# Top-k masked attention with meta tokens, then a gated feed-forward layer

A Trainium2 kernel in Tile, and a series of changes to it. Each change is traced through the code, then its result is given.

The kernel computes one transformer block for 512 tokens and 16 meta tokens: index scores pick 128 keys per query, 16 attention heads run under that mask, and two layer norms surround a gated feed-forward part. TensorE multiplies operands split into a rounded half and a remainder in F32R; ScalarE makes the rounded halves and the exponentials, VectorE and GpSimd the remainders, masks and sums. Generators such as `between`, `pair` and `top_steps` interleave projections, value blocks and the top-k search with one another and with the loops over heads. SBUF tiles rotate through tags (`u`, `kq`, `lg`, `q`) and the eight PSUM banks through `mm`, `S`, `pt` and `av`. A tile gets its slot at its first write, and the framework's semaphores here order the readers of a tile against its writers.

## The inputs

The reference program's inputs, by name, type and shape:

~~~text
x: float32 [1, 512, 1024]
meta_tokens: float32 [16, 1024]
rel_bias: float32 [32, 16]
w_in_attn: float32 [1, 1024, 3656]
w_o_attn: float32 [1, 1024, 1024]
w_pw1: float32 [0, 1024, 2048]
b_pw1: float32 [0, 2048]
w_dw: float32 [0, 31, 1024]
b_dw: float32 [0, 1024]
conv_ln_g: float32 [0, 1024]
conv_ln_b: float32 [0, 1024]
w_pw2: float32 [0, 1024, 1024]
b_pw2: float32 [0, 1024]
ln1_g: float32 [1, 1024]
ln1_b: float32 [1, 1024]
ffn_w_gate: float32 [1, 1024, 2816]
ffn_w_up: float32 [1, 1024, 2816]
ffn_w_down: float32 [1, 2816, 1024]
ln2_g: float32 [1, 1024]
ln2_b: float32 [1, 1024]
~~~

## The kernel

This version passes the check below.

~~~python
import math
from contextlib import ExitStack
import numpy as np
import concourse.bass as bass
import concourse.tile as tile
from concourse import mybir
from concourse._compat import with_exitstack
from concourse.masks import make_identity
F32 = mybir.dt.float32
F32R = mybir.dt.float32r
AF = mybir.ActivationFunctionType
ALU = mybir.AluOpType
PSUM = bass.MemoryType.PSUM
P = 128
D = 1024
T = 528
NM = 16
S = 512
NB = 4
KT = D // P
H = 16
HD = 64
NI = 8
DFF = 2816
NF = DFF // P
TOPK = 128
LN_EPS = 1e-5
ALPHA = 2.0 ** 0.25
IDX_SCALE = 8 ** -0.5 * 64 ** -0.5
BIG = 1e30
NONCAUSAL = -3.0e38
TAKEN = -3.3e38
W = [144 + 128 * b for b in range(NB)]
UNIT = 528
TAGS = {"mm": ("mm", 2), "S": ("S", 3), "pt": ("pt", 2), "av": ("av", 1)}
UNITS = {"u": 28, "kq": 14}
LGW, LGN = 1600, 2
LG_AT = {0: 0, 3: 272, 1: 800, 2: 1072}
META = (0, 3, 1, 2)
CHUNKS = (3,3,3)
NQ = 8
AHEAD = 2
BY_POOL = 3
SHARE = 640
WARM = 8
PIECES = 2
BESIDE = (0,0,1,1,1,1,1,1)
SKEW = 0
TOP_V, TOP_M, TOP_P = (4.8,1.0,0.6)
FILL0 = (5.3,4.0)
FILL = (2.3,2.0,1.3)
LATER = (2.4,1.4)
FEW = 4
SHARE1 = 128
SHARE2 = (256,256,0,256)
LATE = 3
LATER_K = 4
TAIL = 4
REGIONS = [(1, 0, 0, 0, 272), (3, 0, 272, 0, 240), (0, 1, 0, 0, 144), (3, 1, 144, 240, 288), (2, 2, 0, 0, 400)]
BANK_W = [512, 432, 400]
class Logits:
    def __init__(self, x):
        self.x = x
    def at(self, b, lo, hi):
        return self.x[:, LG_AT[b] + lo : LG_AT[b] + hi]
    def blk(self, b):
        return self.at(b, 0, W[b])
    def meta(self):
        rows = self.x.rearrange("p (r c) -> p r c", r=2)[:, :, :544]
        return rows.rearrange("p r (s c) -> p r s c", s=2)[:, :, :, :NM]
class Rows:
    PLACE = {0: (0, 0), 1: (0, 144), 2: (1, 0), 3: (2, 0)}
    WIDTH = [416, 400, 528]
    def __init__(self, unit, name, tag="u"):
        self.t = [unit(f"{name}{i}", tag=tag) for i in range(3)]
    def at(self, b, lo, hi):
        i, off = self.PLACE[b]
        return self.t[i][:, off + lo : off + hi]
    def blk(self, b):
        return self.at(b, 0, W[b])
@with_exitstack
def trunk(ctx, tc, a, out):
    nc = tc.nc
    const = ctx.enter_context(tc.tile_pool(name="const", bufs=1))
    wp = ctx.enter_context(tc.tile_pool(name="wp", bufs=1))
    qp = ctx.enter_context(tc.tile_pool(name="qp", bufs=1))
    up = ctx.enter_context(tc.tile_pool(name="up", bufs=1))
    sm = ctx.enter_context(tc.tile_pool(name="sm", bufs=1))
    ps = ctx.enter_context(tc.tile_pool(name="ps", bufs=1, space=PSUM))
    dp = ctx.enter_context(tc.tile_pool(name="dp", bufs=1, space=bass.MemoryType.DRAM))
    def unit(name, dt=F32, tag="u"):
        return up.tile([P, UNIT], dt, name=name, tag=tag, bufs=UNITS[tag])
    def wide(name, dt=F32):
        return up.tile([P, LGW], dt, name=name, tag="lg", bufs=LGN)
    thirds = []
    def third(name, dt=F32):
        if not thirds or thirds[-1][1] == 3 or thirds[-1][2] != dt:
            thirds.append([wide(name, dt), 0, dt])
        x, i, _ = thirds[-1]
        thirds[-1][1] += 1
        return x[:, i * UNIT : (i + 1) * UNIT]
    def quad(name, n, dt=F32R):
        return qp.tile([P, 4 * UNIT], dt, name=name, tag="q", bufs=NQ)[:, : 4 * n].rearrange("p (j n) -> p j n", j=4)
    def bank(name, tag):
        tag, n = TAGS[tag]
        return ps.tile([P, 512], F32, name=name, tag=tag, bufs=n)
    def small(name, n, bufs=4, dt=F32):
        return sm.tile([P, n], dt, name=name, tag=f"sm{n}", bufs=bufs)
    def act_copy(o, i, scale=1.0):
        nc.scalar.activation(o, i, AF.Copy, scale=scale)
    def sub(eng, o, x, y):
        eng.tensor_tensor(out=o, in0=x, in1=y.bitcast(F32), op=ALU.subtract)
    def raw(name):
        return wp.tile([P, 1056], F32, name=name, tag="wraw", bufs=CHUNKS[0])
    def parted(hi, lo, x, eng):
        act_copy(hi, x)
        sub(eng, lo, x, hi)
    ENG = {"v": nc.vector, "p": nc.gpsimd}
    groups = [
        [("wkw", a["wkw"], 8 * 72, "v")] + [(f"wqi{i}", a["wqi"][i], 1024, "v") for i in range(4)],
        [(f"w{c}{i}", a[f"w{c}"][i], 1024, "p" if i < BY_POOL else "v") for i in range(8) for c in "qk"]
        + [(f"wo{c}", a["wo4"][0, c], 1024, "v") for c in range(4)]
        + [(f"wr{c}", a["wo4"][1, c], 1024, "v") for c in range(4)],
        [(f"w{c}{f}", a[f"w{c}"][f], 1024, e) for f in range(NF) for c, e in (("g", "v" if f else "p"), ("u", "p"))]
        + [(f"wd{th}_{f}", a["wd"][f], 1024, "v") for th in range(2) for f in range(NF - TAIL)],
    ]
    where = {c[0]: (g, i) for g in groups for i, c in enumerate(g)}
    loaded, split, owed = {}, {}, []
    def load(group, i):
        if i < len(group):
            nm, src, n, _ = group[i]
            if nm not in loaded:
                loaded[nm] = raw(f"r_{nm}")[:, :n]
                nc.sync.dma_start(loaded[nm], src)
    def cut(group, i, late=False):
        if i < len(group):
            nm, _, n, eng = group[i]
            if nm not in split:
                load(group, i)
                hi = wp.tile([P, 1024], F32R, name=f"h_{nm}", tag="whi", bufs=CHUNKS[1])[:, :n]
                lo = wp.tile([P, 1024], F32R, name=f"l_{nm}", tag="wlo", bufs=CHUNKS[2])[:, :n]
                act_copy(hi, loaded[nm])
                split[nm] = (hi, lo)
                if late:
                    for e, c0, c1 in ((nc.vector, 0, SHARE), (nc.gpsimd, SHARE, n)):
                        owed.append((e, lo[:, c0:c1], loaded[nm][:, c0:c1], hi[:, c0:c1]))
                else:
                    sub(ENG[eng], lo, loaded[nm], hi)
    def settle(*engs):
        for x in [x for x in owed if not engs or x[0] in engs]:
            sub(*x)
            owed.remove(x)
    def chunk(name):
        group, i = where[name]
        if name not in split:
            cut(group, i)
        settle()
        return split[name]
    def ahead(name, late=False):
        group, i = where[name]
        cut(group, i + 1, late)
        for j in range(2, AHEAD + 2):
            load(group, i + j)
    def rows_load(name, src, tag="u"):
        x = [unit(f"{name}r{k}", tag=tag)[:, :512] for k in range(KT)]
        for k in range(KT):
            nc.sync.dma_start(x[k], src[k])
        return x
    def rows_cut(name, x, k, eng):
        hi, lo = (unit(f"{name}{c}{k}", F32R)[:, :512] for c in "hl")
        parted(hi, lo, x[k], eng)
        return hi, lo
    ctx.enter_context(tc.manual_schedule())
    g_in, g_qk, g_ff = groups
    pieces = {}
    def piece_load(i, z):
        nm, src, n, _ = g_in[i]
        if z == 0:
            pieces[i] = raw(f"r_{nm}")[:, :n]
        n //= PIECES
        nc.sync.dma_start(pieces[i][:, z * n : z * n + n], src[:, z * n : z * n + n])
    def piece_cut(i, z):
        nm, _, n, _ = g_in[i]
        if z == 0:
            split[nm] = [wp.tile([P, 1024], F32R, name=f"{c}_{nm}", tag=f"w{t}", bufs=CHUNKS[j])[:, :n]
                         for j, c, t in ((1, "h", "hi"), (2, "l", "lo"))]
            loaded[nm] = pieces[i]
        n //= PIECES
        parted(*(x[:, z * n : z * n + n] for x in (*split[nm], pieces[i])), nc.vector)
    hq = [(quad(f"hTh{q}", T), quad(f"hTl{q}", T), quad(f"hTr{q}", T, F32)) for q in range(2)]
    hc = [tuple(x[:, k % 4] for x in hq[k // 4]) for k in range(KT)]
    for k in range(KT):
        z, new = k * PIECES // KT, k * PIECES % KT == 0
        if new:
            piece_load(0, z)
        nc.sync.dma_start(hc[k][2], a["hT"][k])
        if new:
            piece_load(1, z)
    hTh, hTl = ([hq[k // 4][i][:, k % 4] for k in range(KT)] for i in range(2))
    ident = const.tile([P, P], F32, name="ident")
    make_identity(nc, ident)
    diag = const.tile([P, NB], F32, name="diag")
    nc.gpsimd.memset(diag, 0.0)
    for g, b in enumerate(META):
        nc.gpsimd.memset(diag[32 * g : 32 * g + 32, b : b + 1], 1.0)
    half_neg = const.tile([P, 1], F32, name="half_neg")
    nc.gpsimd.memset(half_neg, -0.5)
    hm = const.tile([P, KT, 48], F32R, name="hm")
    nc.gpsimd.memset(hm.bitcast(F32), 0.0)
    def mm3(o, terms):
        for i, (lh, ll, rh, rl) in enumerate(terms):
            nc.tensor.matmul(o, lh, rh, start=i == 0, stop=False)
            nc.tensor.matmul(o, lh, rl, start=False, stop=False)
            nc.tensor.matmul(o, ll, rh, start=False, stop=i == KT - 1)
            yield
    def run(steps):
        for _ in steps:
            pass
    def keys(pk, t0, t1, *heads):
        rows = [pk[64 * j : 64 * j + 64, : t1 - t0] for j in range(2)]
        for x, ka in zip(rows, heads):
            act_copy(ka[0:64, t0:t1], x)
        for x, ka in zip(rows, heads):
            sub(nc.vector, ka[64:128, t0:t1], x, ka[0:64, t0:t1])
    def swapped(ka, name):
        kb = unit(name, F32R, "kq")
        nc.sync.dma_start(kb[0:64, :].bitcast(F32), ka[64:128, :].bitcast(F32))
        nc.sync.dma_start(kb[64:128, :].bitcast(F32), ka[0:64, :].bitcast(F32))
        return kb
    def scores(q2, ka, kb, name):
        banks = [bank(f"{name}S{i}", "S") for i in range(3)]
        for b, i, c, k0, n in REGIONS:
            o = banks[i][:, c : c + n]
            nc.tensor.matmul(o, q2[:, b * P : (b + 1) * P], ka[:, k0 : k0 + n], start=True, stop=False)
            nc.tensor.matmul(o, q2[:, b * P : (b + 1) * P], kb[:, k0 : k0 + n], start=False, stop=True)
        return banks
    HALF = ((0, 264), (264, 528))
    def queries(pq, scale, names):
        rows = [pq[64 * j : 64 * j + 64, :] for j in range(2)]
        q2 = [unit(name, F32R, "kq") for name in names]
        for x, q in zip(rows, q2):
            act_copy(q[0:64, :S], x, scale=scale)
        for x, q in zip(rows, q2):
            if scale == 1.0:
                sub(nc.vector, q[64:128, :S], x, q[0:64, :S])
            else:
                nc.vector.scalar_tensor_tensor(
                    q[64:128, :S], x, scale, q[0:64, :S].bitcast(F32), op0=ALU.mult, op1=ALU.subtract
                )
        return q2
    def project(name, n0, n1, o):
        wh, wl = chunk(name)
        return mm3(
            o, [(wh[:, k * P : (k + 1) * P], wl[:, k * P : (k + 1) * P], hTh[k][:, n0:n1], hTl[k][:, n0:n1]) for k in range(KT)]
        )
    def index_queries(i):
        pq = bank(f"p_qi{i}", "mm")
        yield from project(f"wqi{i}", NM, T, pq)
        qi[2 * i : 2 * i + 2] = queries(pq, 1.0, [f"qi{2 * i + j}" for j in range(2)])
    qi = []
    first = index_queries(0)
    warm = bank("warm", "av")
    for _ in range(WARM):
        nc.tensor.matmul(warm[:48, : KT * 48], hm[:, 0, :], hm.rearrange("p k n -> p (k n)"), start=True, stop=True)
    piece_cut(0, 0)
    wh, wl = (x.rearrange("p (k n) -> p k n", k=KT) for x in split["wkw"])
    ki = unit("ki", F32R, "kq")
    wiT = unit("wiT")
    pk = [bank(f"pki{t0}", "S") for t0, _ in HALF]
    kw = [
        mm3(pk[i][:72, :264], [(wh[:, k, :], wl[:, k, :], hTh[k][:, t0:t1], hTl[k][:, t0:t1]) for k in range(KT)])
        for i, (t0, t1) in enumerate(HALF)
    ]
    for k in range(KT):
        z, new = k * PIECES // KT, k * PIECES % KT == 0
        if new and k:
            piece_cut(0, z)
        parted(*hc[k], nc.vector)
        for x in kw:
            next(x)
        if new:
            piece_cut(1, z)
        for _ in range(BESIDE[k]):
            next(first)
        if k == 0:
            load(g_in, 2)
    cut(g_in, 2)
    load(g_in, 3)
    for i, (t0, t1) in enumerate(HALF):
        act_copy(wiT[64:72, t0:t1], pk[i][64:72, :264], scale=IDX_SCALE)
        keys(pk[i], t0, t1, ki)
    kib = swapped(ki, "kib")
    load(g_in, 4)
    for q in range(2):
        for z in range(2):
            nc.gpsimd.tensor_copy(hm[:, 4 * q : 4 * q + 4, 32 * z : 32 * z + 16], hq[q][z][:, :, 0:16].bitcast(F32))
    wvr = rows_load("wv0", a["wv"][0])
    rel, oneh, rsb = (unit(n, tag="kq") for n in ("rel", "oneh", "rsb"))
    nc.sync.dma_start(rel[:32, :H], a["rel"])
    nc.sync.dma_start(oneh[:32, :384], a["onehot"])
    def bias_rows():
        pr = bank("pr", "av")
        nc.tensor.matmul(pr[:H, :384], rel[:32, :H], oneh[:32, :384], start=True, stop=True)
        act_copy(rsb[:H, :384], pr[:H, :384])
        rdram = dp.tile([H, 384], F32, name="rdram")
        nc.sync.dma_start(rdram, rsb[:H, :384])
        rbig = dp.tile([H, P, 384], F32, name="rbig")
        nc.sync.dma_start(rbig, rdram.rearrange("h (o c) -> h o c", o=1).to_broadcast([H, P, 384]))
        return rbig
    v2 = [quad(f"v{t}", 512) for t in range(NB)]
    v2v = [x.rearrange("p g (h d) -> p (g h) d", d=P) for x in v2]
    vmv = [None, None]
    def value_block(hf, t, wv, meanwhile=0.0):
        pv = bank(f"pv{hf}{t}", "pt")
        ts = slice(NM + P * t, NM + P * (t + 1))
        yield from mm3(pv, ((hTh[k][:, ts], hTl[k][:, ts], *wv[k]) for k in range(KT)))
        if meanwhile:
            top(meanwhile)
        pvv = pv.rearrange("p (h d) -> p h d", d=HD)
        dst = v2v[t][:, 8 * hf : 8 * hf + 8]
        act_copy(dst[:, :, 0:64], pvv)
        sub(nc.vector, dst[:, :, 64:128], pvv, dst[:, :, 0:64])
    again = []
    def repeat(r):
        for x in again:
            nc.sync.dma_start(x[r : 2 * r].bitcast(F32), x[0:r].bitcast(F32))
        if r == 64:
            again.clear()
    def value_meta(hf, wv):
        pm = bank(f"pm{hf}", "av")
        for k in range(KT):
            wh, wl = wv[k]
            nc.tensor.matmul(pm[:48, :], hm[:, k, :], wh, start=k == 0, stop=False)
            nc.tensor.matmul(pm[:48, :], hm[:, k, :], wl, start=False, stop=k == KT - 1)
            yield
        top(TOP_M)
        mt, ms = third(f"mt{hf}"), third(f"ms{hf}")
        act_copy(mt[0:16, :512], pm[32:48, :])
        nc.vector.tensor_tensor(out=ms[0:16, :512], in0=pm[0:16, :], in1=mt[0:16, :512], op=ALU.add)
        msv = ms[0:16, :512].rearrange("p (h d) -> p h d", d=HD)
        vmv[hf] = []
        for g in range(2):
            x = unit(f"vm{hf}{g}", F32R)[:, :512]
            src, dst = msv[:, 4 * g : 4 * g + 4, :], x[0:16].rearrange("p (h d) -> p h d", d=P)
            act_copy(dst[:, :, 0:64], src)
            nc.gpsimd.tensor_tensor(out=dst[:, :, 64:128], in0=src, in1=dst[:, :, 0:64].bitcast(F32), op=ALU.subtract)
            again.append(x)
            vmv[hf].append(x.rearrange("p (h d) -> p h d", d=P))
    score = Rows(unit, "score")
    wv = []
    cut(g_in, 3)
    run(first)
    def between():
        for i in range(1, 4):
            yield from index_queries(i)
        for t in range(2):
            yield from value_block(0, t, wv)
    fill = between()
    for h in range(NI):
        for _ in range(4 if h else 5):
            next(fill)
        banks = scores(qi[h], ki, kib, f"i{h}")
        if h == 0:
            pw = bank("pw", "av")
            for b in range(NB):
                nc.tensor.transpose(
                    pw[:, 8 * b : 8 * b + 8], wiT[64:72, NM + P * b : NM + P * (b + 1)], ident[64:72, 64:72]
                )
            wi = const.tile([P, NB * NI], F32, name="wi")
            nc.vector.tensor_copy(wi, pw[:, : NB * NI])
        relu = [third(f"relu{h}_{m}") for m in range(3)]
        for m in range(3):
            nc.scalar.activation(relu[m][:, : BANK_W[m]], banks[m][:, : BANK_W[m]], AF.Relu)
        if h == 3:
            rbig = bias_rows()
        if h == 0:
            cut(g_in, 4)
        if h >= 2:
            wv += [rows_cut("wv0", wvr, k, nc.gpsimd) for k in range(len(wv), min(KT, len(wv) + 2))]
        for b, m, c, k0, n in REGIONS:
            src, dst, w = relu[m][:, c : c + n], score.at(b, k0, k0 + n), wi[:, NI * b + h : NI * b + h + 1]
            if h == 0:
                nc.vector.tensor_scalar(dst, src, w, None, op0=ALU.mult)
            else:
                nc.vector.scalar_tensor_tensor(dst, src, w, dst, op0=ALU.mult, op1=ALU.add)
    def causal(rows, b, fill):
        d = rows.at(b, NM + P * b, NM + P * (b + 1))
        nc.gpsimd.affine_select(d, d, [[-1, P]], ALU.is_ge, fill, base=0, channel_multiplier=1)
    least = third("least")[:, : W[0]]
    mask = score
    bm = Rows(unit, "bm")
    def masked(b):
        if b:
            nc.vector.tensor_scalar(score.blk(b), score.blk(b), -3.2e38, BIG, op0=ALU.is_gt, op1=ALU.mult)
            nc.vector.tensor_copy(bm.at(b, 0, W[b] - 256), mask.at(b, 0, W[b] - 256))
        else:
            nc.vector.tensor_scalar(score.blk(0), least[:, ::-1], -3.2e38, BIG, op0=ALU.is_lt, op1=ALU.mult)
            causal(mask, 0, BIG)
    def top_steps():
        for b in range(NB):
            causal(score, b, NONCAUSAL)
        nc.vector.tensor_scalar(least, score.blk(0)[:, ::-1], -1.0, None, op0=ALU.mult)
        row = [score.blk(b) if b else least for b in range(NB)]
        first = [0] + [SKEW * (b - 1) for b in range(1, NB)]
        rounds = [(W[0] - TOPK) // 8] + [TOPK // 8] * 3
        for r in range(TOPK // 8 + first[-1]):
            blocks = [b for b in range(NB) if first[b] <= r < first[b] + rounds[b]]
            mx = {b: small(f"mx{r}_{b}", 8, bufs=8) for b in blocks}
            for b in blocks:
                nc.vector.max(mx[b], row[b])
                yield W[b] + 60
            for b in blocks:
                nc.vector.match_replace(row[b], mx[b], row[b], TAKEN)
                yield W[b] + 60
            for b in blocks:
                if r == first[b] + rounds[b] - 1:
                    masked(b)
                    yield W[b] + 60
    steps = top_steps()
    budget = [0.0]
    def top(us):
        budget[0] += 960 * us
        while budget[0] > 0:
            cost = next(steps, None)
            if cost is None:
                return
            budget[0] -= cost
    wvr = rows_load("wv1", a["wv"][1], "kq")
    load(g_qk, 0)
    load(g_qk, 1)
    top(TOP_V)
    run(fill)
    cut(g_qk, 0)
    wv0, wv = wv, []
    for t in (2, 3):
        run(value_block(0, t, wv0, TOP_V))
        wv += [rows_cut("wv1", wvr, k, nc.gpsimd) for k in range(2 * t - 4, 2 * t - 2)]
    cut(g_qk, 1)
    run(value_meta(0, wv0))
    Q2, KA, KB = {}, {}, {}
    using = [None]
    def pair(p):
        pq = bank(f"p_q{p}", "mm")
        steps = project(f"wq{p}", NM, T, pq)
        using[0] = f"wq{p}"
        if p < 2:
            ahead(f"wq{p}")
        for k, _ in enumerate(steps):
            if k < KT - 1:
                yield 0.65
        Q2[2 * p], Q2[2 * p + 1] = queries(pq, -0.125, [f"q{2 * p + j}" for j in range(2)])
        yield 0.65
        ka = [unit(f"ka{2 * p + j}", F32R, "kq") for j in range(2)]
        for i, (t0, t1) in enumerate(HALF):
            pk = bank(f"p_k{p}_{i}", "mm")
            steps = project(f"wk{p}", t0, t1, pk[:, :264])
            if i == 0:
                using[0] = f"wk{p}"
                if p < 2:
                    ahead(f"wk{p}")
            for k, _ in enumerate(steps):
                if k < KT - 1:
                    yield 0.33
            keys(pk, t0, t1, *ka)
            if i:
                for j in range(2):
                    KA[2 * p + j], KB[2 * p + j] = ka[j], swapped(ka[j], f"kb{2 * p + j}")
            yield 0.33
    def early(p):
        due = 0.0
        for cost in pair(p):
            due += cost
            if due > 2.6:
                top(TOP_P * due)
                due = 0.0
            if p == 0 and len(wv) < KT:
                wv.append(rows_cut("wv1", wvr, len(wv), nc.gpsimd))
    tzs = {}
    def bias_load(h):
        if h < H:
            tzs[h] = sm.tile([P, 256], F32, name=f"tz{h}", tag="tz", bufs=2)
            nc.sync.dma_start(
                tzs[h], bass.AP(tensor=rbig.tensor, offset=rbig.offset + h * P * 384 + 127, ap=[[383, P], [1, 256]])
            )
    def stream(late=True):
        group, i = g_qk, where[using[0]][1]
        n = sum(c[0] in split for c in group)
        if n < min(i + 3, where["wo3"][1]):
            cut(group, n, late)
            n += 1
        load(group, n)
        load(group, n + 1)
    early(0)
    for t in range(NB):
        if t < 3:
            repeat((16, 32, 64)[t])
        run(value_block(1, t, wv, TOP_V))
    run(value_meta(1, wv))
    bias_load(0)
    bias_load(1)
    repeat(16)
    early(1)
    ahead("wk1")
    repeat(32)
    cut(g_qk, where["wk2"][1])
    top(1000)
    repeat(64)
    att = [None] * 8
    def bias(h, order=(1, 0, 3, 2)):
        if h < H:
            for b in order:
                n = min(W[b], 256)
                nc.gpsimd.tensor_tensor(
                    out=bm.at(b, W[b] - n, W[b]), in0=mask.at(b, W[b] - n, W[b]), in1=tzs[h][:, 256 - n :], op=ALU.add
                )
    def logits(h, banks, order):
        lg, mn = Logits(wide(f"lg{h}")), small(f"mn{h}", 5)
        for i in order:
            b, m, c, k0, n = REGIONS[i]
            init = mn[:, 1:2] if k0 else 3e38
            nc.vector.tensor_tensor_reduce(
                out=lg.at(b, k0, k0 + n), in0=banks[m][:, c : c + n], in1=bm.at(b, k0, k0 + n),
                scale=1.0, scalar=init, op0=ALU.add, op1=ALU.min, accum_out=mn[:, i : i + 1],
            )
        return lg, mn, small(f"den{h}", 4)
    def exps(lg, mn, den, n):
        b, i = ((1, 0), (0, 2), (3, 3), (2, 4))[n]
        nc.scalar.activation(
            lg.blk(b), lg.blk(b), AF.Exp, bias=mn[:, i : i + 1], scale=-1.0, accum_out=den[:, b : b + 1]
        )
    def normalise(h, lg, den, blocks=range(NB)):
        b0, b1 = min(blocks), max(blocks) + 1
        rec = small(f"rec{h}", 4)
        nc.vector.reciprocal(rec[:, b0:b1], den[:, b0:b1])
        for b in blocks:
            nc.gpsimd.tensor_tensor(
                out=lg.blk(b), in0=lg.blk(b), in1=rec[:, b : b + 1].to_broadcast([P, W[b]]), op=ALU.mult
            )
    PLAN = [
        ([(0, b, b * P) for b in range(4)], 512),
        ([(1, b, (b - 1) * P) for b in (1, 2, 3)] + [(3, 3, 384)], 512),
        ([(2, b, (b - 2) * P) for b in (2, 3)], 256),
    ]
    parts, metas = {}, {}
    def meta_parts(h, lg):
        x = metas[h] = sm.tile([P, P], F32R, name=f"mh{h}", tag="mh", bufs=1)
        xv = x.rearrange("p (r s t j) -> p r s t j", r=2, s=2, t=2)
        act_copy(xv[:, :, :, 0, :], lg.meta())
        nc.vector.tensor_tensor(
            out=xv[:, :, :, 1, :], in0=lg.meta(), in1=xv[:, :, :, 0, :].bitcast(F32), op=ALU.subtract
        )
    def turn(h, lg, n):
        pieces, cols = PLAN[n]
        pt = bank(f"pt{h}_{n}", "pt")
        for j, b, c in pieces:
            nc.tensor.transpose(pt[:, c : c + P], lg.at(b, NM + j * P, NM + (j + 1) * P), ident)
        if n == 2:
            nc.tensor.transpose(pt[:, cols : cols + P], metas[h].bitcast(F32), ident)
        return pt
    def part(h, n, pt):
        pieces, cols = PLAN[n]
        hi = unit(f"pt{h}_{n}", F32R)
        lo = hi[:, 256:] if cols == 256 else unit(f"ptl{h}_{n}", F32R)
        act_copy(hi[:, :cols], pt[:, :cols])
        sub(nc.vector, lo[:, :cols], pt[:, :cols], hi[:, :cols])
        parts[h, n] = (hi[:, :cols], lo[:, :cols])
        if n == 2:
            x = unit(f"bd{h}", F32R)[:, :S]
            nc.vector.tensor_tensor(
                out=x.rearrange("p (b q) -> p b q", q=P),
                in0=pt[:, cols : cols + P].rearrange("p (o q) -> p o q", o=1).to_broadcast([P, NB, P]),
                in1=diag.rearrange("p (b o) -> p b o", o=1).to_broadcast([P, NB, P]),
                op=ALU.mult,
            )
            parts[h, 3] = (x,)
    def values(h):
        av = bank(f"av{h}", "av")
        uses = [(0, 0, 0, 512), (1, 1, 0, 384), (3, 1, 384, 128), (2, 2, 0, 256), (-1, 3, 0, 512)]
        for u, (j, n, c, w) in enumerate(uses):
            lhs = vmv[h // 8][h // 4 % 2][:, h % 4, :] if j < 0 else v2v[j][:, h, :]
            pr = parts[h, n]
            for z, x in enumerate(pr):
                nc.tensor.matmul(
                    av[:, 512 - w :], lhs, x[:, c : c + w],
                    start=u == 0 and z == 0, stop=u == 4 and z == len(pr) - 1,
                )
        if att[h // 2] is None:
            att[h // 2] = unit(f"att{h // 2}")
        tmp = unit(f"avt{h}")
        act_copy(tmp[0:64, :S], av[64:128, :])
        o = 64 * (h % 2)
        nc.vector.tensor_tensor(out=att[h // 2][o : o + 64, :S], in0=av[0:64, :], in1=tmp[0:64, :S], op=ALU.add)
    ready = [0]
    athq = []
    ath, atl = [], []
    def halves():
        p = len(ath)
        if p < FEW:
            hi, lo = (unit(f"at{c}{p}", F32R)[:, :S] for c in "hl")
        else:
            if not athq or p == 4:
                athq.append((quad(f"ath{p}", S), quad(f"atl{p}", S)))
            hi, lo = (x[:, p % 4] for x in athq[-1])
        act_copy(hi, att[p][:, :S])
        sub(nc.vector, lo, att[p][:, :S], hi)
        ath.append(hi)
        atl.append(lo)
    def projections():
        for p in range(2, 8):
            yield from pair(p)
        paired.append(True)
        yield from first_outputs()
    po = {}
    def out_terms(hf, k, b):
        bs = slice(b * P, (b + 1) * P)
        if hf == 0:
            wh, wl = (x[:, (k % 2) * 512 : (k % 2) * 512 + 512] for x in chunk(f"wo{k // 2}"))
        else:
            wh, wl = wo1[k]
        for i, (l, r) in enumerate(((ath[k], wh), (ath[k], wl), (atl[k], wh))):
            nc.tensor.matmul(po[hf, b], l[:, bs], r, start=k == 0 and i == 0, stop=k == KT - 1 and i == 2)
    def halved(most=8):
        n = KT if paired else FEW
        for _ in range(most):
            if len(ath) < min(n, ready[0] // 2):
                halves()
    def second_half(c):
        x = loaded[f"wr{c}"]
        if c % 2 == 0:
            woq.append(quad(f"woh{c}", 512))
        hi = woq[-1][:, 2 * (c % 2) : 2 * (c % 2) + 2]
        act_copy(hi.rearrange("p j n -> p (j n)"), x)
        for j in range(2):
            k = 2 * c + j
            lo = (third(f"wol{k}", F32R) if 2 <= k < 5 else unit(f"wol{k}", F32R, "kq" if k < 2 else "u"))[:, :512]
            sub((nc.gpsimd, nc.vector)[c % 2], lo, x[:, 512 * j : 512 * j + 512], hi[:, j])
            wo1.append((hi[:, j], lo))
        load(g_qk, where[f"wr{c}"][1] + 2)
    def first_outputs():
        for b in range(2):
            po[0, b] = bank(f"po0{b}", "mm")
        for k in range(6):
            if k % 2 == 0:
                using[0] = f"wo{k // 2}"
            while len(ath) <= k:
                yield None
            for b in range(2):
                out_terms(0, k, b)
                yield 0.65
        while not free:
            yield None
        for b in (2, 3):
            po[0, b] = bank(f"po0{b}", "S")
        po[1, 0] = bank("po10", "S")
        for k in range(6):
            for b in (2, 3):
                out_terms(0, k, b)
                yield 0.65
            if k == 1:
                cut(g_qk, where["wo3"][1], True)
                load(g_qk, where["wr1"][1])
            if k > 1:
                second_half(k - 2)
        for k in range(6):
            out_terms(1, k, 0)
            yield 0.65
            if k == 0:
                load(g_ff, 0)
                load(g_ff, 1)
            if k > 3:
                cut(g_ff, k - 4)
        for k in (6, 7):
            while len(ath) <= k:
                yield None
            for b in range(NB):
                out_terms(0, k, b)
                yield 0.65
                if k == 7:
                    residual(0, b)
    paired, free, wo1, woq = [], [], [], []
    y, gb1 = [], {}
    def broadcast(names, tiles):
        for n in names:
            for hf in range(2):
                t = tiles[n, hf] = unit(f"{n}_{hf}", tag="kq")[:, :512]
                nc.sync.dma_start(t, a[n][:, hf * 512 : hf * 512 + 512].to_broadcast([P, 512]))
    def x_load():
        for b in range(NB):
            y.append([unit(f"y{b}{hf}", tag="kq")[:, :512] for hf in range(2)])
            for hf in range(2):
                nc.sync.dma_start(y[b][hf], a["x"][b * P : (b + 1) * P, hf * 512 : hf * 512 + 512])
    stats = [small(f"st{b}", 12) for b in range(NB)]
    def residual(hf, b):
        nc.vector.scalar_tensor_tensor(y[b][hf], y[b][hf], ALPHA, po[hf, b], op0=ALU.mult, op1=ALU.add)
        nc.vector.bn_stats(stats[b][:, 6 * hf : 6 * hf + 6], y[b][hf])
    rest = projections()
    due = [0.0]
    def fill(us):
        due[0] += us
        while due[0] > 0:
            cost = next(rest, None)
            if cost is None:
                return
            due[0] -= cost
    bias(0, (0, 1, 2, 3))
    last = None
    for h in range(H + 1):
        while h < H and h not in KB:
            fill(0.1)
        if h < H:
            banks = scores(Q2[h], KA[h], KB[h], f"a{h}")
        if h == H:
            fill(FILL[2])
        if h:
            t0, t1 = turn(h - 1, last, 0), turn(h - 1, last, 1)
        if h < H:
            now = logits(h, banks, range(5) if h else (2, 0, 4, 1, 3))
            if h:
                bias(h + 1)
            if h == H - 1:
                free.append(True)
                broadcast(("g1", "b1"), gb1)
            bias_load(h + 2)
            if h == 0:
                fill(FILL0[0])
            exps(*now, 0)
        if h:
            meta_parts(h - 1, last)
            part(h - 1, 0, t0)
        if h < H:
            exps(*now, 1)
        if h:
            part(h - 1, 1, t1)
        if 0 < h < H:
            normalise(h, now[0], now[2], (0, 1))
        settle(nc.vector)
        if h < H:
            exps(*now, 2)
            exps(*now, 3)
        if h == 0:
            normalise(h, now[0], now[2])
            bias(1)
            stream()
            fill(FILL0[1])
            stream()
        else:
            fill((LATER if paired else FILL)[0])
        if h:
            t2 = turn(h - 1, last, 2)
        if 0 < h < H:
            normalise(h, now[0], now[2], (2, 3))
        settle()
        if h:
            part(h - 1, 2, t2)
            halved(2)
        fill((LATER if paired else FILL)[1])
        if h:
            values(h - 1)
            ready[0] = h
        stream()
        if h < H:
            last = now[0]
        if h == H - 2:
            x_load()
    settle()
    halved()
    fill(1000)
    def finish_norm(b, mv, name, gb, g, o, n):
        r, m = small(f"{name}r{b}", 1, bufs=6), small(f"{name}m{b}", 1, bufs=6)
        nc.vector.tensor_scalar(r, mv[:, 1:2], LN_EPS, None, op0=ALU.add)
        nc.gpsimd.tensor_tensor(out=r, in0=r, in1=half_neg, op=ALU.pow)
        nc.gpsimd.tensor_scalar(m, mv[:, 0:1], r, -1.0, op0=ALU.mult, op1=ALU.mult)
        z = y[b][1][:, n:]
        nc.scalar.activation(z, z, AF.Identity, scale=r, bias=m)
        nc.gpsimd.tensor_tensor(out=z, in0=z, in1=gb[g, 1][:, n:], op=ALU.mult)
        nc.gpsimd.tensor_tensor(out=z, in0=z, in1=gb[o, 1][:, n:], op=ALU.add)
        for q, n in ((0, 512), (1, n)):
            if not n:
                continue
            z = y[b][q][:, :n]
            nc.vector.scalar_tensor_tensor(z, z, mv[:, 0:1], gb[g, q][:, :n], op0=ALU.subtract, op1=ALU.mult)
            nc.vector.scalar_tensor_tensor(z, z, r, gb[o, q][:, :n], op0=ALU.mult, op1=ALU.add)
    h1 = [(quad(f"h1h{q}", S), quad(f"h1l{q}", S)) for q in range(2)]
    h1h, h1l = ([h1[k // 4][i][:, k % 4] for k in range(KT)] for i in range(2))
    def norm(b):
        mv = small(f"mv{b}", 2)
        nc.vector.bn_aggr(mv, stats[b])
        finish_norm(b, mv, "n", gb1, "g1", "b1", SHARE1)
    def turn_norm(b):
        for q in range(2):
            pt = bank(f"tz{b}{q}", "pt")
            for i in range(4):
                nc.tensor.transpose(pt[:, i * P : (i + 1) * P], y[b][q][:, i * P : (i + 1) * P], ident)
            ptv = pt.rearrange("p (i n) -> p i n", i=4)
            hi, lo = (x[:, :, b * P : (b + 1) * P] for x in h1[q])
            act_copy(hi, ptv)
            sub(nc.vector, lo, ptv, hi)
    for b in range(NB):
        if b:
            po[1, b] = bank(f"po1{b}", "mm")
        for k in range(0 if b else 6, KT):
            out_terms(1, k, b)
            if b > 1 and k == LATE:
                turn_norm(b - 2)
        residual(1, b)
        norm(b)
        if b == 0:
            load(g_ff, 2)
    hh, hl = [], []
    hq = []
    def widen(nm, o, n0, n1):
        wh, wl = chunk(nm)
        return mm3(
            o[:, n0:n1],
            ((wh[:, k * P : (k + 1) * P], wl[:, k * P : (k + 1) * P], h1h[k][:, n0:n1], h1l[k][:, n0:n1]) for k in range(KT)),
        )
    for f in range(NF):
        pg = [bank(f"p_wg{f}", "mm"), bank(f"p_wu{f}", "S")]
        for n0, n1 in ((0, 2 * P), (2 * P, S)) if f == 0 else ((0, S),):
            for o, nm in zip(pg, (f"wg{f}", f"wu{f}")):
                if n1 == S:
                    ahead(nm)
                for k, _ in enumerate(widen(nm, o, n0, n1)):
                    if n1 < S and k == LATER_K:
                        turn_norm(2 + (nm == "wu0"))
        if f == NF - 1:
            ahead("wd0_0")
        sg = third(f"sg{f}")[:, :S]
        nc.scalar.activation(sg, pg[0], AF.Silu)
        nc.vector.tensor_tensor(out=sg, in0=pg[1], in1=sg, op=ALU.mult)
        if f < 8:
            if f % 4 == 0:
                hq.append((quad(f"hh{f}", S), quad(f"hl{f}", S)))
            hi, lo = (x[:, f % 4] for x in hq[f // 4])
        else:
            hi, lo = unit(f"hh{f}", F32R)[:, :S], unit(f"hl{f}", F32R)[:, :S]
        act_copy(hi, sg)
        sub(nc.vector, lo, sg, hi)
        hh.append(hi)
        hl.append(lo)
    gb2 = {}
    broadcast(("g2", "b2"), gb2)
    last, kept = [], []
    def keep(f):
        i = (f - 1) // 4
        if f % 4 == 1 and i < TAIL:
            kept.append(raw(f"r_last{i}")[:, :1024])
            nc.sync.dma_start(kept[i], a["wd"][NF - TAIL + i])
        if f % 4 == 3 and i < TAIL:
            if i % 2 == 0:
                last.append((quad(f"wdh{i}", 512), quad(f"wdl{i}", 512)))
                last.append(last[-1])
            hi, lo = last[i] = tuple(
                x[:, 2 * (i % 2) : 2 * (i % 2) + 2].rearrange("p j n -> p (j n)") for x in last[i]
            )
            parted(hi, lo, kept[i], nc.vector)
    for th in range(2):
        outs = [(b, c, c + 512) for b in (2 * th, 2 * th + 1) for c in (0, 512)]
        tags = ("pt", "pt", "av", "S")
        if th:
            outs[3:] = [(3, 512, 768), (3, 768, 1024)]
            tags = ("mm", "mm", "S", "S", "S")
        pd = {o: bank(f"pd{o[0]}{o[1]}", t)[:, : o[2] - o[1]] for o, t in zip(outs, tags)}
        steps = [(f, o) for f in range(NF - TAIL) for o in outs] + [(f, o) for o in outs for f in range(NF - TAIL, NF)]
        done = {}
        for f, o in steps:
            b, c0, c1 = o
            if f < NF - TAIL:
                wh, wl = chunk(f"wd{th}_{f}")
                if o == outs[0]:
                    ahead(f"wd{th}_{f}")
                    if th == 0:
                        keep(f)
            else:
                wh, wl = last[f - NF + TAIL]
                if th == 0 and o == outs[0] and f < NF - 1:
                    i = where["wd1_0"][1] + f - NF + TAIL
                    cut(g_ff, i)
                    load(g_ff, i + 2)
            bs = slice(b * P, (b + 1) * P)
            for i, (l, r) in enumerate(((hh[f], wh), (hh[f], wl), (hl[f], wh))):
                nc.tensor.matmul(
                    pd[o], l[:, bs], r[:, c0:c1], start=f == 0 and i == 0, stop=f == NF - 1 and i == 2
                )
            if f < NF - 1:
                continue
            if b not in done:
                done[b] = (small(f"su{b}", 18, bufs=2), [])
            su, n = done[b]
            z = y[b][c0 // 512][:, c0 % 512 : c0 % 512 + c1 - c0]
            nc.vector.scalar_tensor_tensor(z, z, ALPHA, pd[o], op0=ALU.mult, op1=ALU.add)
            nc.vector.bn_stats(su[:, 6 * len(n) : 6 * len(n) + 6], z)
            n.append(z)
            if c1 < D:
                continue
            mv = small(f"mw{b}", 2)
            nc.vector.bn_aggr(mv, su[:, : 6 * len(n)])
            finish_norm(b, mv, "f", gb2, "g2", "b2", SHARE2[b])
            for q, lo, hi, eng in ((0, 0, 512, nc.sync), (1, 0, SHARE2[b], nc.scalar), (1, SHARE2[b], 512, nc.sync)):
                if lo < hi:
                    eng.dma_start(out[b * P : (b + 1) * P, q * 512 + lo : q * 512 + hi], y[b][q][:, lo:hi])
def _by_column(w, n):
    k = w.shape[0] // P
    return np.ascontiguousarray(w.reshape(k, P, n, P).transpose(2, 1, 0, 3).reshape(n, P, k * P))
def _by_row(w):
    return np.ascontiguousarray(w.reshape(KT, P, 2, 512).transpose(2, 0, 1, 3))
def _onehot():
    m = np.zeros((32, 384), np.float32)
    for i in range(384):
        d = max(255 - i, 0)
        b = d if d < 16 else min(16 + int(math.log(d / 16) / math.log(128 / 16) * 16), 31)
        m[31, i] += 1.0
        m[b, i] -= 1.0
    return m
def kernel(**inputs):
    import concourse.bacc as bacc
    from concourse.bass_utils import run_bass_kernel_spmd
    v = {k: np.asarray(inputs[k]) for k in inputs}
    w = v["w_in_attn"][0]
    h = np.concatenate([v["meta_tokens"], v["x"][0]], axis=0)
    arrays = {
        "hT": h.T.reshape(KT, P, T),
        "x": v["x"][0],
        "rel": v["rel_bias"],
        "onehot": _onehot(),
        "wkw": w[:, 3584:3656].reshape(KT, P, 72).transpose(1, 0, 2).reshape(P, KT * 72),
        "wqi": _by_column(w[:, 3072:3584], 4),
        "wv": _by_row(w[:, 2048:3072]),
        "wq": _by_column(w[:, 0:1024], 8),
        "wk": _by_column(w[:, 1024:2048], 8),
        "wo4": _by_row(v["w_o_attn"][0]).reshape(2, 4, 2, P, 512).transpose(0, 1, 3, 2, 4).reshape(2, 4, P, 1024),
        "wg": _by_column(v["ffn_w_gate"][0], NF),
        "wu": _by_column(v["ffn_w_up"][0], NF),
        "wd": v["ffn_w_down"][0].reshape(NF, P, D),
        "g1": v["ln1_g"],
        "b1": v["ln1_b"],
        "g2": v["ln2_g"],
        "b2": v["ln2_b"],
    }
    nc = bacc.Bacc("TRN2", target_bir_lowering=False, num_devices=1)
    feed, aps = {}, {}
    for name, x in arrays.items():
        x = np.ascontiguousarray(x)
        feed[f"in_{name}"] = x
        aps[name] = nc.dram_tensor(f"in_{name}", x.shape, mybir.dt.from_np(x.dtype), kind="ExternalInput").ap()
    out = nc.dram_tensor("out", (S, D), F32, kind="ExternalOutput").ap()
    with tile.TileContext(nc, schedule_with_timeline_sim=True) as tc:
        trunk(tc, aps, out)
    r = run_bass_kernel_spmd(nc, [feed], core_ids=[0])
    return r.results[0]["out"].reshape(1, S, D)
~~~

## The check

Each version is built for the chip and then run in the instruction-level simulator with its race detector on. The run must end, and the outputs must be finite and agree with the reference within bounds. A version can fail by a data race (a PSUM bank conflict among them), a semaphore race, a deadlock, NaN or inf, wrong values, a read of memory that it has not written, or a refusal by the build. The simulator fills memory that was never written with NaN and refuses most reads of bytes that still belong to an earlier tile. Tile gives a tile its slot at its first write; tiles of one tag take their slots in the order in which the code first writes them, while other ready work may be reordered; a deadlock over slots is found when the kernel is built.

## Change 1, to the kernel above

~~~diff
--- before.py
+++ after.py
@@ -341,10 +341,11 @@
         vmv[hf] = []
         for g in range(2):
             x = unit(f"vm{hf}{g}", F32R)[:, :512]
-            src, dst = msv[:, 4 * g : 4 * g + 4, :], x[0:16].rearrange("p (h d) -> p h d", d=P)
+            src, dst = msv[:, 4 * g : 4 * g + 4, :], x[0:32].rearrange("p (h d) -> p h d", d=P)
             act_copy(dst[:, :, 0:64], src)
             nc.gpsimd.tensor_tensor(out=dst[:, :, 64:128], in0=src, in1=dst[:, :, 0:64].bitcast(F32), op=ALU.subtract)
-            again.append(x)
+            for r in (16, 32, 64):
+                nc.sync.dma_start(x[r : 2 * r].bitcast(F32), x[0:r].bitcast(F32))
             vmv[hf].append(x.rearrange("p (h d) -> p h d", d=P))
     score = Rows(unit, "score")
     wv = []
@@ -386,7 +387,7 @@
     def causal(rows, b, fill):
         d = rows.at(b, NM + P * b, NM + P * (b + 1))
         nc.gpsimd.affine_select(d, d, [[-1, P]], ALU.is_ge, fill, base=0, channel_multiplier=1)
-    least = third("least")[:, : W[0]]
+    least = sm.tile([P, W[0]], F32, name="least")
     mask = score
     bm = Rows(unit, "bm")
     def masked(b):
@@ -492,19 +493,14 @@
         load(group, n + 1)
     early(0)
     for t in range(NB):
-        if t < 3:
-            repeat((16, 32, 64)[t])
         run(value_block(1, t, wv, TOP_V))
     run(value_meta(1, wv))
     bias_load(0)
     bias_load(1)
-    repeat(16)
     early(1)
     ahead("wk1")
-    repeat(32)
     cut(g_qk, where["wk2"][1])
     top(1000)
-    repeat(64)
     att = [None] * 8
     def bias(h, order=(1, 0, 3, 2)):
         if h < H:
@@ -543,7 +539,7 @@
     ]
     parts, metas = {}, {}
     def meta_parts(h, lg):
-        x = metas[h] = sm.tile([P, P], F32R, name=f"mh{h}", tag="mh", bufs=1)
+        x = metas[h] = sm.tile([P, P], F32R, name=f"mh{h}", tag="mh", bufs=2)
         xv = x.rearrange("p (r s t j) -> p r s t j", r=2, s=2, t=2)
         act_copy(xv[:, :, :, 0, :], lg.meta())
         nc.vector.tensor_tensor(
@@ -569,7 +565,7 @@
             nc.vector.tensor_tensor(
                 out=x.rearrange("p (b q) -> p b q", q=P),
                 in0=pt[:, cols : cols + P].rearrange("p (o q) -> p o q", o=1).to_broadcast([P, NB, P]),
-                in1=diag.rearrange("p (b o) -> p b o", o=1).to_broadcast([P, NB, P]),
+                in1=diag.rearrange("p (b q) -> p b q", q=P),
                 op=ALU.mult,
             )
             parts[h, 3] = (x,)
~~~

The change widens `dst` in `value_meta` to 32 partitions, issues its doubling DMAs at once, moves `least` to `sm`, gives `mh` two buffers, and views `diag` as `p (b q)`. Two things are to be checked: whether `src` and `dst` cover the same partitions in the copy and the subtraction, and whether `diag` holds the columns that its view with `q=P` requires.

`msv` is built from `ms[0:16, :512]`, so `src` has 16 partitions. `dst` now comes from `x[0:32]` and has 32. `act_copy(dst[:, :, 0:64], src)` hands both to one `nc.scalar.activation`, which works partition by partition, so output partitions 16 to 31 have no input. The copy cannot be formed. The subtraction after it has the same disagreement, `in0=src` with 16 partitions against 32. Both stand in the pass `g == 0` of `run(value_meta(0, wv0))`.

`diag` is still `const.tile([P, NB], F32, name="diag")` with four columns, while `p (b q)` with `q=P` needs a multiple of 128. This second fault lies in `part` under `n == 2`, first called in the head loop at `h == 1`, well after `value_meta(0, wv0)`.

The pools are a third fault: `const` 2,240, `wp` 37,248, `qp` 67,584, `up` 101,504 and `sm` 4,928 bytes make 213,504 per partition, above about 208 KiB. Those sizes follow from all tiles of the body, so the activation is met first.

Verdict: the build refuses it.

Result: the version was refused by the build.

~~~text
AssertionError: activation partition size mismatch: AP[0] has 32 partitions, AP[1] has 16 partitions
  line 440, in trunk: run(value_meta(0, wv0))
  line 217, in run: for _ in steps:
  line 345, in value_meta: act_copy(dst[:, :, 0:64], src)
  line 110, in act_copy: nc.scalar.activation(o, i, AF.Copy, scale=scale)
~~~

## Change 2, to the kernel above

~~~diff
--- before.py
+++ after.py
@@ -199,13 +199,13 @@
     hTh, hTl = ([hq[k // 4][i][:, k % 4] for k in range(KT)] for i in range(2))
     ident = const.tile([P, P], F32, name="ident")
     make_identity(nc, ident)
-    diag = const.tile([P, NB], F32, name="diag")
+    diag = const.tile([P, S], mybir.dt.bfloat16, name="diag")
     nc.gpsimd.memset(diag, 0.0)
     for g, b in enumerate(META):
-        nc.gpsimd.memset(diag[32 * g : 32 * g + 32, b : b + 1], 1.0)
+        nc.gpsimd.memset(diag[32 * g : 32 * g + 32, b * P : (b + 1) * P], 1.0)
     half_neg = const.tile([P, 1], F32, name="half_neg")
     nc.gpsimd.memset(half_neg, -0.5)
-    hm = const.tile([P, KT, 48], F32R, name="hm")
+    hm = unit("hm", F32R, "kq")[:, : KT * 64].rearrange("p (k n) -> p k n", k=KT)
     nc.gpsimd.memset(hm.bitcast(F32), 0.0)
     def mm3(o, terms):
         for i, (lh, ll, rh, rl) in enumerate(terms):
@@ -261,7 +261,7 @@
     first = index_queries(0)
     warm = bank("warm", "av")
     for _ in range(WARM):
-        nc.tensor.matmul(warm[:48, : KT * 48], hm[:, 0, :], hm.rearrange("p k n -> p (k n)"), start=True, stop=True)
+        nc.tensor.matmul(warm[:64, :], hm[:, 0, :], hm.rearrange("p k n -> p (k n)"), start=True, stop=True)
     piece_cut(0, 0)
     wh, wl = (x.rearrange("p (k n) -> p k n", k=KT) for x in split["wkw"])
     ki = unit("ki", F32R, "kq")
@@ -311,7 +311,7 @@
     v2v = [x.rearrange("p g (h d) -> p (g h) d", d=P) for x in v2]
     vmv = [None, None]
     def value_block(hf, t, wv, meanwhile=0.0):
-        pv = bank(f"pv{hf}{t}", "pt")
+        pv = bank(f"pv{hf}{t}", "mm")
         ts = slice(NM + P * t, NM + P * (t + 1))
         yield from mm3(pv, ((hTh[k][:, ts], hTl[k][:, ts], *wv[k]) for k in range(KT)))
         if meanwhile:
@@ -320,31 +320,26 @@
         dst = v2v[t][:, 8 * hf : 8 * hf + 8]
         act_copy(dst[:, :, 0:64], pvv)
         sub(nc.vector, dst[:, :, 64:128], pvv, dst[:, :, 0:64])
-    again = []
-    def repeat(r):
-        for x in again:
-            nc.sync.dma_start(x[r : 2 * r].bitcast(F32), x[0:r].bitcast(F32))
-        if r == 64:
-            again.clear()
     def value_meta(hf, wv):
-        pm = bank(f"pm{hf}", "av")
+        pm = bank(f"pm{hf}", "mm")
         for k in range(KT):
             wh, wl = wv[k]
-            nc.tensor.matmul(pm[:48, :], hm[:, k, :], wh, start=k == 0, stop=False)
-            nc.tensor.matmul(pm[:48, :], hm[:, k, :], wl, start=False, stop=k == KT - 1)
+            nc.tensor.matmul(pm[:64, :], hm[:, k, :], wh, start=k == 0, stop=False)
+            nc.tensor.matmul(pm[:64, :], hm[:, k, :], wl, start=False, stop=k == KT - 1)
             yield
         top(TOP_M)
         mt, ms = third(f"mt{hf}"), third(f"ms{hf}")
-        act_copy(mt[0:16, :512], pm[32:48, :])
-        nc.vector.tensor_tensor(out=ms[0:16, :512], in0=pm[0:16, :], in1=mt[0:16, :512], op=ALU.add)
-        msv = ms[0:16, :512].rearrange("p (h d) -> p h d", d=HD)
+        act_copy(mt[0:32, :512], pm[32:64, :])
+        nc.vector.tensor_tensor(out=ms[0:32, :512], in0=pm[0:32, :], in1=mt[0:32, :512], op=ALU.add)
+        msv = ms[0:32, :512].rearrange("p (h d) -> p h d", d=HD)
         vmv[hf] = []
         for g in range(2):
             x = unit(f"vm{hf}{g}", F32R)[:, :512]
-            src, dst = msv[:, 4 * g : 4 * g + 4, :], x[0:16].rearrange("p (h d) -> p h d", d=P)
+            src, dst = msv[:, 4 * g : 4 * g + 4, :], x[0:32].rearrange("p (h d) -> p h d", d=P)
             act_copy(dst[:, :, 0:64], src)
             nc.gpsimd.tensor_tensor(out=dst[:, :, 64:128], in0=src, in1=dst[:, :, 0:64].bitcast(F32), op=ALU.subtract)
-            again.append(x)
+            for r in (16, 32, 64):
+                nc.sync.dma_start(x[r : 2 * r].bitcast(F32), x[0:r].bitcast(F32))
             vmv[hf].append(x.rearrange("p (h d) -> p h d", d=P))
     score = Rows(unit, "score")
     wv = []
@@ -386,7 +381,7 @@
     def causal(rows, b, fill):
         d = rows.at(b, NM + P * b, NM + P * (b + 1))
         nc.gpsimd.affine_select(d, d, [[-1, P]], ALU.is_ge, fill, base=0, channel_multiplier=1)
-    least = third("least")[:, : W[0]]
+    least = sm.tile([P, W[0]], F32, name="least")
     mask = score
     bm = Rows(unit, "bm")
     def masked(b):
@@ -492,19 +487,14 @@
         load(group, n + 1)
     early(0)
     for t in range(NB):
-        if t < 3:
-            repeat((16, 32, 64)[t])
         run(value_block(1, t, wv, TOP_V))
     run(value_meta(1, wv))
     bias_load(0)
     bias_load(1)
-    repeat(16)
     early(1)
     ahead("wk1")
-    repeat(32)
     cut(g_qk, where["wk2"][1])
     top(1000)
-    repeat(64)
     att = [None] * 8
     def bias(h, order=(1, 0, 3, 2)):
         if h < H:
@@ -569,7 +559,7 @@
             nc.vector.tensor_tensor(
                 out=x.rearrange("p (b q) -> p b q", q=P),
                 in0=pt[:, cols : cols + P].rearrange("p (o q) -> p o q", o=1).to_broadcast([P, NB, P]),
-                in1=diag.rearrange("p (b o) -> p b o", o=1).to_broadcast([P, NB, P]),
+                in1=diag.rearrange("p (b q) -> p b q", q=P),
                 op=ALU.mult,
             )
             parts[h, 3] = (x,)
~~~

The change stores `diag` full-width in bfloat16, puts a 64-column `hm` in a `kq` slot, moves `pv` and `pm` to `mm`, places `least` in `sm`, and doubles the `vm` rows inside `value_meta`. Two things are to be checked: whether `kq` tiles written while `hm` is live get slots without depending on later code, and whether all 128 rows of each `vm` tile hold the meta values `values` needs.

`hm` is the first `kq` tile written. Thirteen more follow up to the end of the index loop: `ki`, `kib`, `rel`, `oneh`, `rsb` and `qi0` to `qi7`, so 14 slots hold them without reuse. Their last accesses, in `bias_rows` and in `scores` up to `h == 7`, precede `rows_load("wv1", a["wv"][1], "kq")`, whose eight tiles draw on those 13 slots. Four of these are cut before `early(0)`, so the six tiles of `pair(0)` make at most 1 + 4 + 6 = 11. `value_meta(1, wv)` reads `hm` last, ahead of `early(1)`.

Columns 16–31 and 48–63 of each `hm` group keep the memset's zeros, so `ms` holds meta values in rows 0–15 and zeros in rows 16–31. The DMA with `r` = 16 replaces rows 16–31 by rows 0–15; `r` = 32 and 64 then double, each ordered behind the one it reads. All eight 16-row groups match the halves in `bd`.

`pv` and `pm` open one at a time in `mm`. Without `least`, the slices `mt0`, `ms0` and `mt1` fill the ninth `lg` tile and `ms1` opens a tenth; all are read out inside `value_meta`, before `lg0` is written. The pools total 212,448 bytes of about 212,800.

Verdict: it passes the check.

Result: the version passed the check.

## Change 3, on top of change 2

~~~diff
--- before.py
+++ after.py
@@ -381,7 +381,7 @@
     def causal(rows, b, fill):
         d = rows.at(b, NM + P * b, NM + P * (b + 1))
         nc.gpsimd.affine_select(d, d, [[-1, P]], ALU.is_ge, fill, base=0, channel_multiplier=1)
-    least = sm.tile([P, W[0]], F32, name="least")
+    least = third("least")[:, : W[0]]
     mask = score
     bm = Rows(unit, "bm")
     def masked(b):
~~~

The change allocates `least` through `third`, as a slice of a shared `lg` tile, instead of as its own tile in `sm`. Two things are to be checked: whether every access to the `lg` tile shared by `least`, `mt0` and `ms0` precedes the first write that needs its slot, and whether the regrouping of later `third` slices leaves `mt1` and `ms1` a slot when they are written.

The 24 `relu` slices fill eight `lg` tiles of three, so `third("least")` opens a ninth, and `mt0` and `ms0` take its other slices. The ninth is first written in the first `top(TOP_V)`, after the index loop has read every `relu` slice. That call's 4,608 units end on the `max` steps of round `r == 1`; the call inside `value_block(0, 2)` goes on to `masked(0)`, the last reader of `least`. `mt0` and `ms0` are read out inside `value_meta(0, wv0)`. The tile two places later is `lg0`, first written by `logits` at `h == 0`, after all of these.

`mt1` finds three slices taken and opens a tenth tile, with `ms1` as its second slice. The ninth holds one of the `LGN` = 2 slots; the other belonged to the `relu7` slices, whose readers ended with the index loop. `value_meta(1, wv)` finishes with `mt1` and `ms1` before `lg0` and `lg1` are written. The next `third` call, `wol2`, has dtype F32R, so `thirds[-1][2] != dt` opens a new tile and the tenth is not extended.

Verdict: it passes the check.

Result: the version passed the check.

## Change 4, on top of change 2

~~~diff
--- before.py
+++ after.py
@@ -33,7 +33,7 @@
 W = [144 + 128 * b for b in range(NB)]
 UNIT = 528
 TAGS = {"mm": ("mm", 2), "S": ("S", 3), "pt": ("pt", 2), "av": ("av", 1)}
-UNITS = {"u": 28, "kq": 14}
+UNITS = {"u": 29, "kq": 14}
 LGW, LGN = 1600, 2
 LG_AT = {0: 0, 3: 272, 1: 800, 2: 1072}
 META = (0, 3, 1, 2)
@@ -205,7 +205,7 @@
         nc.gpsimd.memset(diag[32 * g : 32 * g + 32, b * P : (b + 1) * P], 1.0)
     half_neg = const.tile([P, 1], F32, name="half_neg")
     nc.gpsimd.memset(half_neg, -0.5)
-    hm = unit("hm", F32R, "kq")[:, : KT * 64].rearrange("p (k n) -> p k n", k=KT)
+    hm = const.tile([P, KT, 64], F32R, name="hm")
     nc.gpsimd.memset(hm.bitcast(F32), 0.0)
     def mm3(o, terms):
         for i, (lh, ll, rh, rl) in enumerate(terms):
~~~

The change moves the 64-column `hm` from a `kq` slot to its own tile in `const` and raises the count of `u` slots from 28 to 29. Two things are to be checked: whether all SBUF pools together still fit in a partition with the added `hm` and `u` bytes, and whether the `hm` tile has the shape that the warm-up and `value_meta` matmuls read.

`const` now holds `ident` 512, `diag` 1,024, `half_neg` 32 after padding, `wi` 128 and `hm` 8 × 64 × 4 = 2,048 bytes per partition, 3,744 in all. `wp` takes 3 × (4,224 + 4,096 + 4,096) = 37,248 and `qp` 8 × 8,448 = 67,584. `up` takes 29 × 2,112 for `u`, 14 × 2,112 for `kq` and 2 × 6,400 for `lg`, 103,616. These four make 212,192.

The Trainium skill's page "SBUF — State Buffer" gives about 208 KiB, 212,992 bytes, per partition once the descriptor scratch is taken. That leaves at most 800 for `sm`, the pool opened last in SBUF. Its `tz` tag alone needs 2 × 1,024 = 2,048; with `mh` 512, `least` 576 and the padded small tags 1,280, it needs 4,416. `sm` cannot be placed.

The shape of `hm` is in order: `[P, KT, 64]` gives `hm[:, k, :]` 64 columns for `warm[:64, :]` and `pm[:64, :]`, and 512 when flattened. The build is stopped by the pool sizes alone.

Verdict: the build refuses it.

Result: the version was refused by the build.

~~~text
ValueError: Not enough space for pool "sm" with 4.3125 kb per partition, max_allocated=0 in MemoryType.SB. There was 0.625 kb per partition left
  Pool allocated at kernel.py:88
  line 938, in kernel: trunk(tc, aps, out)
~~~

## Change 5, to the kernel above

~~~diff
--- before.py
+++ after.py
@@ -311,7 +311,7 @@
     v2v = [x.rearrange("p g (h d) -> p (g h) d", d=P) for x in v2]
     vmv = [None, None]
     def value_block(hf, t, wv, meanwhile=0.0):
-        pv = bank(f"pv{hf}{t}", "pt")
+        pv = bank(f"pv{hf}{t}", "mm")
         ts = slice(NM + P * t, NM + P * (t + 1))
         yield from mm3(pv, ((hTh[k][:, ts], hTl[k][:, ts], *wv[k]) for k in range(KT)))
         if meanwhile:
~~~

The change allocates the PSUM bank `pv` of `value_block` from tag `mm` instead of tag `pt`. Two things are to be checked: whether each `pv` and each `p_qi`, `p_q` or `p_k` bank gets one of the two `mm` slots without waiting on code written later, and whether `act_copy` and `sub` finish reading a `pv` before its slot receives the next tile.

In code order the `mm` banks are `p_qi0` to `p_qi3`, `pv00` to `pv03`, `p_q0`, `p_k0_0`, `p_k0_1`, `pv10` to `pv13`, then `p_q1` and the rest. `run(first)` ends `p_qi0` before `between` starts; `between` goes through `index_queries(1)` to `(3)` and two value blocks with `yield from`, one after another. `run(fill)` ends it, and the remaining value blocks and `early` calls each run to their end. So until `early(1)` ends, after which the order of the `mm` banks is as before, only one of these banks is open at a time, and when one is first written, every access to the bank two places back stands earlier in the code. No slot waits on later code.

`value_block` ends with `act_copy(dst[:, :, 0:64], pvv)` and `sub(nc.vector, dst[:, :, 64:128], pvv, dst[:, :, 0:64])`. A slot is released only after all accessors of its tile, so the next holder's first matmul waits for both reads. Each tile is one whole 2 KiB bank. The Trainium skill's page "PSUM — Partial Sum Buffer" confines the clearing by a group's first matmul to its bank, so the other `mm` bank keeps its partial sums.

Verdict: it passes the check.

Result: the version passed the check.

## Change 6, on top of change 2

~~~diff
--- before.py
+++ after.py
@@ -199,7 +199,7 @@
     hTh, hTl = ([hq[k // 4][i][:, k % 4] for k in range(KT)] for i in range(2))
     ident = const.tile([P, P], F32, name="ident")
     make_identity(nc, ident)
-    diag = const.tile([P, S], mybir.dt.bfloat16, name="diag")
+    diag = const.tile([P, S], F32, name="diag")
     nc.gpsimd.memset(diag, 0.0)
     for g, b in enumerate(META):
         nc.gpsimd.memset(diag[32 * g : 32 * g + 32, b * P : (b + 1) * P], 1.0)
~~~

The change makes the 512-column `diag` tile in `const` F32 instead of bfloat16. Two things are to be checked: whether the SBUF pools together still fit in a partition with the larger `diag`, and whether the `tensor_tensor` that forms `bd` accepts an F32 `diag` beside its PSUM input and multiplies by the same zeros and ones.

`diag` is `[P, S]`, 512 columns, so F32 makes it 2,048 bytes per partition where bfloat16 took 1,024. With `ident` 512, `half_neg` padded to 32 and `wi` 128, `const` comes to 2,720. `wp` takes 37,248, `qp` 8 × 8,448 = 67,584, and `up` 42 × 2,112 + 2 × 6,400 = 101,504. Together these four pools hold 209,056.

The Trainium skill's page "SBUF — State Buffer" leaves about 208 KiB, 212,992 bytes, of a partition, so at most 3,936 remain for `sm`. Its tiles are `tz` 2,048, `mh` 512 and `least` 576; the small tags, each tile padded to 32 bytes, add `sm8` 256, `sm12` 256, `sm1` 192, `sm18` 192 and 128 each for `sm5`, `sm4` and `sm2`. That is 4,416, which is at least 480 too many, so `sm` cannot be placed.

The multiplication in `part` is in order: `in0` from `pt` is its only PSUM input, `in1` is F32 in SBUF, and the memsets write the same zeros and ones in either dtype. The added 1,024 bytes alone stop the build.

Verdict: the build refuses it.

Result: the version was refused by the build.

~~~text
ValueError: Not enough space for pool "sm" with 4.3125 kb per partition, max_allocated=0 in MemoryType.SB. There was 3.6875 kb per partition left
  Pool allocated at kernel.py:88
  line 938, in kernel: trunk(tc, aps, out)
~~~
